# A change to a kernel

A Trainium2 kernel in Tile for eight cores. Each change is traced through the code before it is run; then its result is given, and at the end why.

## The inputs

From the reference program:

~~~python
D_MODEL = 1024
BATCH = 1
SEQ = 2048
DEPTH = 1
CTX_LEN = 256
GRID_W = 64
HG_HEADS = 8
HG_HEAD_DIM = 128
HG_WIDTH = HG_HEADS * HG_HEAD_DIM
CONV_GROUPS = 8
CONV_WIDTH = 1024
CONV_K = 3
MIX_WIDTH = HG_WIDTH + CONV_WIDTH
HG_COLS = 5 * HG_WIDTH
CONV_COLS = 4 * CONV_WIDTH
IN_COLS = HG_COLS + CONV_COLS
CHUNK = 64
EPS = 1e-6
kernel_name = 'hymba_hgrn2_shortconv_prefix_dit'
_drawn_inputs = setup_float32
def setup_float32(seed: int = 0) -> dict:
    key = jax.random.key(0)
    ks = jax.random.split(key, 13)
    f32 = jnp.float32
    x = jax.random.normal(ks[0], (BATCH, SEQ, D_MODEL), f32)
    c = jax.random.normal(ks[1], (BATCH, D_MODEL), f32)
    ctx = jax.random.normal(ks[2], (BATCH, CTX_LEN, D_MODEL), f32)
    c_ctx = jax.random.normal(ks[3], (D_MODEL,), f32)
    norm_w = 1.0 + 0.02 * jax.random.normal(ks[4], (DEPTH, D_MODEL), f32)
    w_ada = 0.5 * D_MODEL ** -0.5 * jax.random.normal(ks[5], (DEPTH, D_MODEL, 3 * D_MODEL), f32)
    b_ada = 0.02 * jax.random.normal(ks[6], (DEPTH, 3 * D_MODEL), f32)
    w_in = D_MODEL ** -0.5 * jax.random.normal(ks[7], (DEPTH, D_MODEL, IN_COLS), f32)
    hg_lb_logits = 0.1 * jax.random.normal(ks[8], (2, DEPTH + 1, HG_WIDTH), f32)
    hg_onorm_w = 1.0 + 0.02 * jax.random.normal(ks[9], (DEPTH, HG_HEAD_DIM), f32)
    conv_w = CONV_K ** -0.5 * jax.random.normal(ks[10], (DEPTH, CONV_K, CONV_WIDTH), f32)
    w_out = MIX_WIDTH ** -0.5 * jax.random.normal(ks[11], (DEPTH, MIX_WIDTH, D_MODEL), f32)
    final_norm_w = 1.0 + 0.02 * jax.random.normal(ks[12], (D_MODEL,), f32)
    return {'x': x, 'c': c, 'ctx': ctx, 'c_ctx': c_ctx, 'norm_w': norm_w, 'w_ada': w_ada,
            'b_ada': b_ada, 'w_in': w_in, 'hg_lb_logits': hg_lb_logits, 'hg_onorm_w': hg_onorm_w,
            'conv_w': conv_w, 'w_out': w_out, 'final_norm_w': final_norm_w}
def setup_float32(seed=0):
    import zlib
    import numpy as np
    out = dict(_drawn_inputs(seed))
    spreads = {}
    factors = {'ctx': 64.0,
     'c_ctx': 64.0,
     'norm_w': 6.53,
     'b_ada': 2.905,
     'hg_lb_logits': 33.684,
     'hg_onorm_w': 64.0,
     'final_norm_w': 8.357}
    for name, (base, spread) in spreads.items():
        noise = np.random.default_rng([zlib.crc32(name.encode()), seed]).standard_normal(out[name].shape)
        drawn = base * np.exp(spread * noise) if base else spread * noise
        out[name] = __import__('jax').numpy.asarray(drawn.astype(out[name].dtype))
    for name, factor in factors.items():
        out[name] = (out[name] * factor).astype(out[name].dtype)
    return out
def setup_inputs():
    return {k: jnp.asarray(v).astype(jnp.bfloat16) for k, v in setup_float32(0).items()}
~~~

## The kernel

This version passes the check below. Parts that the changes do not touch are left out, as marked.

~~~python
from concourse import mybir
import concourse.bass as bass
from concourse.masks import make_identity
from concourse.libnrt import (
    PhysicalAddress,
    get_dma_mask_from_physical,
    logical_to_physical_core_id,
)
BF = mybir.dt.bfloat16
F32 = mybir.dt.float32
I32 = mybir.dt.int32
U16 = mybir.dt.uint16
A = mybir.AluOpType
# ... lines 14 to 16 left out
GROUPS = [list(range(8))]
# ... lines 18 to 24 left out
def kernel(tc, ins, outs):
    nc = tc.nc
    out = outs[0]
    V, G, S, PE, SY = nc.vector, nc.gpsimd, nc.scalar, nc.tensor, nc.sync
    pid = SY.partition_id()
    with (
        tc.sbuf_pool(name="cst", bufs=1) as cst,
        tc.sbuf_pool(name="wk", bufs=1) as wk,
        tc.psum_pool(name="psum", bufs=2) as pp,
    ):
        def bank(tag, name, dt=F32, n=512):
            return pp.tile([128, n], dt, name=name, tag=tag)
        S.preload_act_table_set("silu_and_others")
        crow = cst.tile([16, 128], BF, name="crow")
        rows = cst.tile([19, 128], BF, name="rows")
        S.dma_start(out=crow[0:8, :], in_=ins["c"][0].rearrange("(k p) -> k p", p=128))
        SY.dma_start(out=crow[8:16, :], in_=ins["c_ctx"][:].rearrange("(k p) -> k p", p=128))
        wada = cst.tile([128, 8, 384], BF, name="wada", tag="ycv0")
        S.dma_start(out=wada[:], in_=ins["w_ada"][0].rearrange("(k p) c -> p k c", p=128))
        SY.dma_start(out=rows[16:19, :], in_=ins["b_ada"][0].rearrange("(k p) -> k p", p=128))
        G.dma_start(out=rows[0:8, :], in_=ins["norm_w"][0].rearrange("(k p) -> k p", p=128))
        G.dma_start(out=rows[8:12, :], in_=ins["hg_lb_logits"][:, :, :].rearrange("a b p -> (a b) p"))
        G.dma_start(out=rows[12:15, :], in_=ins["conv_w"][0])
        G.dma_start(out=rows[15:16, :], in_=ins["hg_onorm_w"][:, :])
        xo = [cst.tile([128, 1024], BF, name=f"xo{h}") for h in range(2)]
        xc = cst.tile([32, 1024], BF, name="xc", tag="xc")
        for h in range(2):
            for gg in range(2):
                SY.dma_start(out=xo[h][64 * gg:64 * gg + 64, :],
                             in_=ins["x"][0, bass.ds(pid * 64 + 512 * (2 * h + gg), 64), :])
        SY.dma_start(out=xc[:], in_=ins["ctx"][0, bass.ds(pid * 32, 32), :])
        W = [cst.tile([128, 8, 128], BF, name=f"W{j}", tag=f"W{j}") for j in range(9)]
        wv = ins["w_in"][0].rearrange("(k p) (j c) -> p j k c", p=128, j=9)
        wo = [None] + [cst.tile([128, 4, 1024], BF, name=f"wo{q_}") for q_ in range(1, 4)]
        wos = cst.tile([128, 3, 4, 128], BF, name="wos", tag="KT8", bufs=2)
        wos0 = cst.tile([128, 4, 128], BF, name="wos0")
        woc = ins["w_out"][0].rearrange("(q k p) c -> p q k c", p=128, k=4)
        def load_w(j, after=None):
            if after is not None:
                V.tensor_copy(out=W[j][0:1, 0, 0:1], in_=after)
            return SY.dma_start(out=W[j][:], in_=wv[:, j, :, bass.ds(pid * 128, 128)])
        load_w(2)
        ident = cst.tile([128, 128], BF, name="ident")
        make_identity(nc, ident[:])
        ones = cst.tile([128, 128], BF, name="ones")
        V.memset(ones[:], 1.0)
        mhalf = cst.tile([128, 4], F32, name="mhalf")
        V.memset(mhalf[:], -0.5)
        ip = cst.tile([128, 32], I32, name="ip")
        it = cst.tile([128, 32], I32, name="it")
        G.iota(ip[:], pattern=[[0, 32]], base=0, channel_multiplier=1)
        G.iota(it[:], pattern=[[1, 32]], base=0, channel_multiplier=0)
        V.tensor_scalar(out=ip[:], in0=ip[:], scalar1=31, scalar2=None, op0=A.bitwise_and)
        V.tensor_tensor(out=ip[:], in0=ip[:], in1=it[:], op=A.bitwise_xor)
        masks = cst.tile([128, 5, 32], U16, name="masks")
        for l in range(5):
            V.tensor_scalar(out=masks[:, l, :], in0=ip[:], scalar1=float(1 << l), scalar2=None, op0=A.is_ge)
        startup = tc.manual_schedule(engines={mybir.EngineType.PE, mybir.EngineType.Activation, mybir.EngineType.DVE})
        startup.__enter__()
        pc0 = bank("tp", "pc0", BF, 1024)
        PE.transpose(pc0[:, 0:16], crow[:, :], ident[0:16, 0:16])
        sc = cst.tile([128, 2, 8], BF, name="sc")
        S.activation(out=sc[:].rearrange("p a k -> p (a k)"), in_=pc0[:, 0:16], func=AF.Silu)
        pada = bank("tp", "pada")
        for b in range(3):
            for k in range(8):
                PE.matmul(pada[:, 2 * b:2 * b + 2], lhsT=wada[:, k, b * 128:(b + 1) * 128],
                          rhs=sc[:, :, k], start=(k == 0), stop=(k == 7))
        pcol = bank("lv", "pcol", BF, 1024)
        PE.transpose(pcol[:, 0:19], rows[:, :], ident[0:19, 0:19])
        cols = cst.tile([128, 35], F32, name="cols")
        V.tensor_copy(out=cols[:, 16:35], in_=pcol[:, 0:19])
        ada1 = cst.tile([128, 3, 2], F32, name="ada1")
        ada = cst.tile([128, 8, 6], F32, name="ada")
        V.tensor_tensor(out=ada1[:], in0=pada[:, 0:6].rearrange("p (b v) -> p b v", b=3),
                        in1=cols[:, 32:35].unsqueeze(2).broadcast_to([128, 3, 2]), op=A.add)
        load_w(3, ada1[0:1, 0, 0:1])
        hT = [cst.tile([128, 8, 512 if g < 4 else 256], BF, name=f"hT{g}", tag=f"hT{g}") for g in range(5)]
        acc = tc.collective(replica_groups=GROUPS, shared_outs=[ada[:]] + [t[:] for t in hT + wo[1:]], sems=9)
        cc = acc.__enter__()
        inc = cc.remote_dma_broadcast_einops(
            ada[:], ada1[:].rearrange("p b v -> p (b v)"), remote_sem=cc.sems[5], repeat="R p f -> S p R f")
        cc.wait_inc(cc.sems[5], inc, acquire=[ada[:]])
        ssq = cst.tile([128, 3], F32, name="ssq")
        rr = cst.tile([128, 3], F32, name="rr")
        junk = cst.tile([128, 1024], BF, name="junk")
        hs = [cst.tile([128, 8, 2, 64], BF, name=f"hs{h}", tag=f"hs{h}") for h in range(2)] + [cst.tile([128, 8, 32], BF, name="hs2")]
        def stats(h):
            n = 128 if h < 2 else 32
            x = (xo + [xc])[h]
            S.activation(out=junk[0:n, :], in_=x[:], func=AF.Square, accum_out=ssq[0:n, h:h + 1])
            sl = slice(h, h + 1)
            G.tensor_scalar(out=rr[0:n, sl], in0=ssq[0:n, sl], scalar1=1.0 / 1024, scalar2=EPS, op0=A.mult, op1=A.add)
            G.tensor_tensor(out=rr[0:n, sl], in0=rr[0:n, sl], in1=mhalf[0:n, 0:1], op=A.pow)
            dg = wk.tile([128, 128], BF, name="dg", tag="dg", bufs=2)
            V.tensor_scalar(out=dg[0:n, 0:n], in0=ident[0:n, 0:n], scalar1=rr[0:n, sl], scalar2=None, op0=A.mult)
            pts = []
            for b in range(2):
                pt = bank("pj" if h == 0 else "cj" if h == 1 else "tp", f"pt{h}b{b}")
                for k in range(4):
                    PE.matmul(pt[:, k * n:(k + 1) * n], lhsT=x[:, (4 * b + k) * 128:(4 * b + k + 1) * 128],
                              rhs=dg[0:n, 0:n], start=True, stop=True)
                pts.append(pt)
            return pts
        def evac(h, pts):
            n, v = (128, 0) if h < 2 else (32, 1)
            for k in range(8):
                i = pts[k // 4][:, (k % 4) * n:(k % 4 + 1) * n]
                if h < 2:
                    i = i.rearrange("p (g t) -> p g t", g=2)
                    o = hs[h][:, k]
                else:
                    o = hs[h][:, k, :]
                if k < 4:
                    V.tensor_scalar(out=o, in0=i, scalar1=gs[:, v, k:k + 1],
                                    scalar2=sh[:, v, k:k + 1], op0=A.mult, op1=A.add)
                else:
                    S.activation(out=o, in_=i, func=AF.Identity, scale=gs[:, v, k:k + 1], bias=sh[:, v, k:k + 1])
        def share(g):
            src = hs[g // 2][:, :, g % 2, :] if g < 4 else hs[2][:]
# ... lines 145 to 156 stand in the diff
            n = NCH[h]
            T.append([cst.tile([128, 2, 128 >> l, n], F32, name=f"T{h}{l}", tag=f"T{n}_{l}", bufs=2 if l == 7 else 1) for l in range(8)])
            th.append([T[h][0][:, d] for d in range(2)])
            T16.append([cst.tile([128, 2, 128 >> l, n], BF, name=f"Tb{h}{l}", tag=f"Tb{n}_{l}") for l in range(7)])
            K.append(cst.tile([128, 2, 128, n], BF, name=f"K{h}"))
            VT.append(cst.tile([128, n, 128], BF, name=f"VT{h}"))
            if h < 2:
                Q.append(cst.tile([128, 2, 128, n], BF, name=f"Q{h}"))
# ... lines 165 to 201 stand in the diff
            t = T16[h][l][:].rearrange("p d (b e) c -> p d b e c", e=2)
            dT, dA = d
            nb = 64 >> l
            a = x[:, dA, :, e]
            return V.tensor_tensor(out=a, in0=a,
                            in1=t[:, dT, :, 1 - e, :].unsqueeze(2).broadcast_to([128, nb, c, n]), op=A.mult)
        def update(h, l):
            scale_blocks(h, l, K[h], (0, 0), 0)
            scale_blocks(h, l, K[h], (1, 1), 1)
            if h < 2:
                scale_blocks(h, l, Q[h], (0, 1), 1)
                return scale_blocks(h, l, Q[h], (1, 0), 0)
        def interleaved(arr, l, j, ch):
            c = 1 << l
            full = arr[:]
            pstride = full.ap[0][0]
            off = full.offset + (32 * j) * 8 + ch
            return bass.AP(full.tensor, off, [[pstride, 128], [2 * c * 8, 16 // c], [128 * 8 + c * 8, 2], [8, c]])
        def merged(arr, l):
            c = 1 << l
            full = arr[:]
            x = cst.tile([128, 128, 8], BF, name="X", tag=f"hs{l % 2}")
            S.activation(
                out=x[:].rearrange("p (b e i) c -> p b e (i c)", e=2, i=c), func=AF.Copy,
                in_=bass.AP(full.tensor, full.offset,
# ... lines 227 to 233 stand in the diff
            kd = cst.tile([128, 128, 8], BF, name="kd", tag="xc")
            V.tensor_tensor(out=kd[:], in0=K[h][:, 0], in1=K[h][:, 1], op=A.add)
            ps = bank("lv", f"lvd{h}")
            for ch in range(8):
                for j in range(4):
# ... lines 239 to 250 stand in the diff
                                  rhs=interleaved(Q[h], l, j, ch), start=True, stop=True, tile_position=(0, 32 * j))
# ... lines 252 to 260 stand in the diff
                    b = slice(32 * j, 32 * j + 32)
                    o = slice(32 * (j ^ 1), 32 * (j ^ 1) + 32)
                    PE.matmul(ps[b, 32 * ch:32 * ch + 32], lhsT=K[h][:, j & 1, b, ch], rhs=Q[h][:, (j & 1) ^ 1, o, ch],
                              start=True, stop=True, tile_position=(0, 32 * j))
            for j in range(4):
                b = slice(32 * j, 32 * j + 32)
# ... lines 267 to 272 stand in the diff
                    b = slice(32 * j, 32 * j + 32)
                    e = j // 2
                    o = slice(64 * (1 - e), 64 * (1 - e) + 64)
                    PE.matmul(ps[b, 64 * ch:64 * ch + 64], lhsT=K[h][:, e, b, ch], rhs=Q[h][:, 1 - e, o, ch],
                              start=True, stop=True, tile_position=(0, 32 * j))
            for e in range(2):
# ... lines 279 to 285 stand in the diff
            for d in range(2):
                ps = bank("tp", f"kt{h}{d}", BF, 1024)
                for ch in range(n):
                    PE.transpose(ps[:, ch * 128:(ch + 1) * 128], K[h][:, d, :, ch], ident[:])
                S.activation(out=KT[h][:, d].rearrange("p c k -> p (c k)"), in_=ps[:, 0:128 * n], func=AF.Copy)
        St = [[cst.tile([128, 8, 128], BF, name=f"St{d}{h}") for h in range(2)] for d in range(2)]
        sctx = cst.tile([128, 2, 128], BF, name="sctx")
        def state(d, c):
            return St[d][c // 8][:, c % 8, :]
        def ubank(d, chunks):
            ps = bank(("tp", "pj")[d], f"u{d}c{chunks[0]}")
            for i, c in enumerate(chunks):
                h, ch = (2, c - 16) if c >= 16 else (c // 8, c % 8)
                PE.matmul(ps[:, 128 * i:128 * i + 128], lhsT=KT[h][:, d, ch, :], rhs=VT[h][:, ch, :], start=True, stop=True)
            return ps
        def decay(d, c):
            h, ch = (2, c - 16) if c >= 16 else (c // 8, c % 8)
            return T[h][7][:, d, 0, ch:ch + 1]
        def ctx_states():
            for d in range(2):
                order = ((16, 17), (17, 16))[d]
                ps = ubank(d, order)
                V.tensor_copy(out=sctx[:, d, :], in_=ps[:, 0:128])
                V.scalar_tensor_tensor(out=state(d, 0 if d == 0 else 15), in0=sctx[:, d, :], scalar=decay(d, order[1]),
                                       in1=ps[:, 128:256], op0=A.mult, op1=A.add)
        def chain(plan):
            banks = [ubank(d, ch) for d, ch in plan]
            for i in range(4):
                for (d, ch), ps in zip(plan, banks):
                    c = ch[i]
                    nx = c + 1 if d == 0 else c - 1
                    if 0 <= nx <= 15:
                        V.scalar_tensor_tensor(out=state(d, nx), in0=state(d, c), scalar=decay(d, c),
                                               in1=ps[:, 128 * i:128 * i + 128], op0=A.mult, op1=A.add)
        yhg = [cst.tile([128, 8, 128], BF, name=f"yhg{h}") for h in range(2)]
        ycv = [cst.tile([128, 8, 128], BF, name=f"ycv{h}", tag=f"ycv{h}") for h in range(2)]
        sg = [cst.tile([128, 512], BF, name=f"sg{g}", tag=f"sg{g}") for g in range(4)]
        def slot(y, g):
            return y[g // 2][:, :, 64 * (g % 2):64 * (g % 2) + 64]
        def byrank(a):
            return a.rearrange("p (r i) -> p r i", i=64)
        def outputs(g):
            h, c0 = g // 2, 4 * (g % 2)
            po = bank("lv" if g >= 2 else "pj", f"po{g}")
            for i in range(4):
                ch, c = c0 + i, 4 * g + i
                o = po[:, i * 128:(i + 1) * 128]
# ... lines 333 to 338 stand in the diff
            for i in range(4):
                PE.matmul(p2[:, i:i + 1], lhsT=sq[:, 128 * i:128 * i + 128], rhs=ones[:, 0:1], start=True, stop=True)
# ... lines 341 to 351 stand in the diff
            V.scalar_tensor_tensor(out=y1[:], in0=po[:], scalar=cols[:, 31:32], in1=rs_[:], op0=A.mult, op1=A.mult)
            V.tensor_tensor(out=slot(yhg, g), in0=byrank(y1[:]), in1=byrank(sg[g][:]), op=A.mult)
        up = [cst.tile([128, 8, 66], BF, name=f"up{i}") for i in range(2)]
        for u in up:
# ... lines 356 to 389 stand in the diff
        warm = bank("lv", "warm")
        for _ in range(10):
            PE.matmul(warm[:, 0:128], lhsT=ones[:], rhs=ones[:], start=True, stop=True)
        adav = ada[:].rearrange("p r (b v) -> p v (r b)", v=2)
        gs = cst.tile([128, 2, 8], F32, name="gs")
        sh = cst.tile([128, 2, 8], F32, name="sh")
        for v in range(2):
            V.scalar_tensor_tensor(out=gs[:, v, :], in0=adav[:, v, 8:16], scalar=1.0,
                                   in1=cols[:, 16:24], op0=A.add, op1=A.mult)
            V.tensor_copy(out=sh[:, v, :], in_=adav[:, v, 0:8])
        fa = cst.tile([128, 2], F32, name="fa")
        fb = cst.tile([128, 2], F32, name="fb")
        dl = cst.tile([128, 2], F32, name="dl")
        lg = cols[:, 24:28].rearrange("p (a b) -> p a b", b=2)
        V.tensor_tensor(out=dl[:], in0=lg[:, :, 0], in1=lg[:, :, 1], op=A.subtract)
        S.activation(out=dl[:], in_=dl[:], func=AF.Tanh, scale=0.5)
        V.tensor_scalar(out=fb[:], in0=dl[:], scalar1=-0.25, scalar2=0.25, op0=A.mult, op1=A.add)
        V.tensor_scalar(out=fa[:], in0=dl[:], scalar1=0.25, scalar2=0.75, op0=A.mult, op1=A.add)
        evac(0, p0)
        i0, i1 = share(0), share(1)
        load_w(0, hs[0][0:1, 7, 0, 0:1])
        load_w(1, hs[0][0:1, 7, 0, 0:1])
        for _ in range(36):
            PE.matmul(warm[:, 0:128], lhsT=ones[:], rhs=hs[0][:, 7].rearrange("p g t -> p (g t)"), start=True, stop=True)
        evac(1, p1)
        evac(2, p2)
        i2, i3, i4 = share(2), share(3), share(4)
        startup.__exit__(None, None, None)
        for j in (4, 7, 5, 8, 6):
            wl = load_w(j, hs[2][0:1, 7, 0:1])
        fnw = cst.tile([128, 1024], BF, name="fnw")
        V.tensor_copy(out=wos0[0:1, 0, 0:1], in_=hs[2][0:1, 7, 0:1])
        V.tensor_copy(out=wos[0:1, 0, 0, 0:1], in_=hs[2][0:1, 7, 0:1])
        for q_ in range(4):
# ... lines 424 to 508 stand in the diff
                        V.tensor_scalar(out=s2[:, 2:3], in0=s2[:, 0:1], scalar1=1.0 / 1024, scalar2=EPS, op0=A.mult, op1=A.add)
                V.tensor_scalar(out=s2[:, 3:4], in0=s2[:, 1:2], scalar1=1.0 / 1024, scalar2=s2[:, 2:3], op0=A.mult, op1=A.add)
                G.tensor_tensor(out=s2[:, 3:4], in0=s2[:, 3:4], in1=mhalf[:, 0:1], op=A.pow)
                for c in range(2):
                    cs = slice(512 * c, 512 * c + 512)
                    fo = cst.tile([128, 512], BF, name=f"fo{h}{c}", tag=f"sg{2 * h + c}")
                    V.scalar_tensor_tensor(out=fo[:], in0=pc[c][:], scalar=s2[:, 3:4], in1=fnw[:, cs], op0=A.mult, op1=A.mult)
                    r_ = fcc.sems[2 * h + c]
                    for arm in tc.SwitchCoreId([mybir.EngineType.Pool], n=128):
                        r = arm.logical % 8
                        base = arm.logical - r
                        t = logical_to_physical_core_id(base)
                        pa = PhysicalAddress.from_phys(t)
                        m = get_dma_mask_from_physical(int(arm) % 128, t)
                        fcc.remote_dma(fin[h][c][:, r, :], fo[:], remote_sem=r_, pid=pa.pnc, routing_id=pa.rid,
                                      dma_engine_mask=m)
                        if r == 0 and c == 1:
                            tot = sum(bin(get_dma_mask_from_physical(logical_to_physical_core_id(base + s), t)).count("1")
                                      for s in range(8))
                            for cc_ in range(2):
                                fcc.wait_inc(fcc.sems[2 * h + cc_], tot, acquire=[fin[h][cc_][:]])
                with tc.If(pid == 0):
                    for c in range(2):
                        for gg in range(2):
# ... lines 533 to 535 stand in the diff
~~~

## The check

Each version is built for the chip and then run in the instruction-level simulator with its race detector on. The run must end, and the outputs must be finite and agree with the reference within bounds. A version can fail by a data race, a semaphore race, a deadlock, NaN or inf, wrong values, a read of memory that it has not written, or a refusal by the build. The simulator fills memory that was never written with NaN and refuses most reads of bytes that still belong to an earlier tile. Tile gives a tile its slot at its first write; tiles of one tag take their slots in the order in which the code first writes them, while other ready work may be reordered; a deadlock over slots is found when the kernel is built. The race detector takes semaphore waits and drains, with what follows from them, as order. Queue order serves between TensorE's matmuls and transposes, except in the row-tile case below; on another engine it does not order a compute instruction's write after an earlier compute instruction's read, whatever the distance. It also counts as data races, when nothing orders them, two engines on one PSUM bank and 32-partition quadrant, reads included; two matmuls from different row tiles of one tiling mode into one bank and quadrant; and two Pool instructions in which different Q7 cores both read or both write the same 16 partitions, the cores being counted from each operand's start partition. A wait on an engine's compute instruction covers its earlier compute instructions. Most reads of SBUF or PSUM bytes last written under another tensor's name are refused, padding included.

## Change 1, to the kernel above

~~~diff
--- before.py
+++ after.py
@@ -145,12 +145,6 @@
             return cc.remote_dma_broadcast_einops(hT[g][:], src, remote_sem=cc.sems[g], repeat="R p k t -> S p k (R t)")
         def arrive(g, inc):
             cc.wait_inc(cc.sems[g], inc, acquire=[hT[g][:]])
-        def proj(j, g, tag):
-            n = 512 if g < 4 else 256
-            ps = bank(tag, f"pj{j}g{g}")
-            for k in range(8):
-                PE.matmul(ps[:, 0:n], lhsT=W[j][:, k, :], rhs=hT[g][:, k, :], start=(k == 0), stop=(k == 7))
-            return ps
         NCH = (8, 8, 2)
         th, T, T16, K, Q, q, VT = [], [], [], [], [], [], []
         for h in range(3):
@@ -165,37 +159,61 @@
                 q.append(cst.tile([128, 128, n], BF, name=f"q{h}", tag="q", bufs=2))
         def place(g):
             return (g // 2, 4 * (g % 2), 4) if g < 4 else (2, 0, 2)
-        def zproj(g):
+        pend, ready = [], []
+        def block(tag, name, steps, evac):
+            while sum(t == tag for t, _, _ in pend) > 1:
+                flush(1)
+            ps = bank(tag, name)
+            for u in steps(ps):
+                u()
+                yield
+            pend.append((tag, name, lambda: evac(ps)))
+        def flush(n=None):
+            for _ in range(len(pend) if n is None else n):
+                _, name, ev = pend.pop(0)
+                ev()
+                ready.append(name)
+        def cols_of(j, g):
+            n = 512 if g < 4 else 256
+            def steps(ps):
+                return [lambda k=k: PE.matmul(ps[:, 0:n], lhsT=W[j][:, k, :], rhs=hT[g][:, k, :],
+                                              start=(k == 0), stop=(k == 7)) for k in range(8)]
+            return steps
+        def zblock(g, d):
             h, c0, n = place(g)
-            for d in range(2):
-                ps = proj(2 + d, g, "pj")
-                S.activation(out=th[h][d][:, :, c0:c0 + n].rearrange("p t c -> p c t"),
+            def evac(ps):
+                f = th[h][d][:, :, c0:c0 + n]
+                S.activation(out=f.rearrange("p t c -> p c t"),
                              in_=ps[:, 0:128 * n].rearrange("p (c t) -> p c t", t=128), func=AF.Tanh, scale=0.5)
-                f = th[h][d][:, :, c0:c0 + n]
                 S.activation(out=f, in_=f, func=AF.Identity, scale=fb[:, d:d + 1], bias=fa[:, d:d + 1])
-        def qproj(g):
+            return block("pj", f"z{g}{d}", cols_of(2 + d, g), evac)
+        def qblock(g):
             h, c0, n = place(g)
-            ps = proj(0, g, "pj")
-            S.activation(out=q[h][:, :, c0:c0 + n].rearrange("p t c -> p c t"),
-                         in_=ps[:].rearrange("p (c t) -> p c t", t=128), func=AF.Copy)
-        def vproj(g):
+            def evac(ps):
+                S.activation(out=q[h][:, :, c0:c0 + n].rearrange("p t c -> p c t"),
+                             in_=ps[:].rearrange("p (c t) -> p c t", t=128), func=AF.Copy)
+            return block("pj", f"q{g}", cols_of(0, g), evac)
+        def vblock(g):
             h, c0, n = place(g)
-            ps = bank("pj", f"pj1g{g}")
-            for i in range(n):
-                for k in range(8):
-                    mm = PE.matmul(ps[:, i * 128:(i + 1) * 128], lhsT=hT[g][:, k, 128 * i:128 * i + 128],
-                                   rhs=W[1][:, k, :], start=(k == 0), stop=(k == 7))
-            S.activation(out=VT[h][:, c0:c0 + n, :].rearrange("p c v -> p (c v)"), in_=ps[:, 0:128 * n], func=AF.Copy)
-            return mm
-        def fprep(h):
+            def steps(ps):
+                def unit(i, k0):
+                    for k in range(k0, k0 + 4):
+                        PE.matmul(ps[:, i * 128:(i + 1) * 128], lhsT=hT[g][:, k, 128 * i:128 * i + 128],
+                                  rhs=W[1][:, k, :], start=(k == 0), stop=(k == 7))
+                return [lambda i=i, k0=k0: unit(i, k0) for i in range(n) for k0 in (0, 4)]
+            def evac(ps):
+                S.activation(out=VT[h][:, c0:c0 + n, :].rearrange("p c v -> p (c v)"), in_=ps[:, 0:128 * n], func=AF.Copy)
+            return block("pj", f"v{g}", steps, evac)
+        def kprep(h):
             for d in range(2):
                 V.tensor_scalar(out=K[h][:, d], in0=th[h][d], scalar1=-1.0, scalar2=1.0, op0=A.mult, op1=A.add)
+        def tree(h):
             for l in range(7):
-                S.activation(out=T16[h][l][:], in_=T[h][l][:], func=AF.Copy)
                 src = T[h][l][:].rearrange("p d (b e) c -> p (d b) e c", e=2)
-                node = G.tensor_tensor(out=T[h][l + 1][:].rearrange("p d b c -> p (d b) c"),
-                                       in0=src[:, :, 0, :], in1=src[:, :, 1, :], op=A.mult)
-            return node
+                G.tensor_tensor(out=T[h][l + 1][:].rearrange("p d b c -> p (d b) c"),
+                                in0=src[:, :, 0, :], in1=src[:, :, 1, :], op=A.mult)
+        def cast(h, l):
+            S.activation(out=T16[h][l][:], in_=T[h][l][:], func=AF.Copy)
         def scale_blocks(h, l, arr, d, e):
             n, c = NCH[h], 1 << l
             x = arr[:, :, :, :].rearrange("p m (b e i) c -> p m b e i c", e=2, i=c)
@@ -227,7 +245,7 @@
                             [[full.ap[0][0], 128], [2 * c * 8, 64 // c], [128 * 8 + c * 8, 2], [1, 8 * c]]))
             return x
         At = []
-        def intra(h):
+        def intra(h, nf):
             At.append(cst.tile([128, 8, 128], BF, name=f"At{h}"))
             at = At[h]
             D = wk.tile([128, 8, 32], BF, name="D", tag="D", bufs=2)
@@ -239,12 +257,15 @@
                     b = slice(32 * j, 32 * j + 32)
                     PE.matmul(ps[b, 32 * ch:32 * ch + 32], lhsT=kd[:, b, ch], rhs=q[h][:, b, ch],
                               start=True, stop=True, tile_position=(0, 32 * j))
+            x = merged(K[h], 0)
+            cast(h, 1)
             S.activation(out=D[:].rearrange("p c t -> p (c t)"), in_=ps[:, 0:256], func=AF.Copy)
             V.tensor_tensor(out=Q[h][:, 1], in0=q[h][:], in1=T16[h][0][:, 0], op=A.mult)
             V.tensor_tensor(out=Q[h][:, 0], in0=q[h][:], in1=T16[h][0][:, 1], op=A.mult)
             for l in range(5):
+                flush()
+                fill(nf)
                 ps = bank("lv", f"lv{l}h{h}")
-                x = merged(K[h], l)
                 for ch in range(8):
                     for j in range(4):
                         PE.matmul(ps[32 * j:32 * j + 32, 32 * ch:32 * ch + 32], lhsT=x[:, 32 * j:32 * j + 32, ch],
@@ -252,9 +273,16 @@
                 V.copy_predicated(out=D[:], mask=masks[:, l, :].unsqueeze(1).broadcast_to([128, 8, 32]),
                                   data=ps[:, 0:256].rearrange("p (c t) -> p c t", t=32))
                 update(h, l)
+                if l < 4:
+                    x = merged(K[h], l + 1)
+                if l < 5:
+                    cast(h, l + 2)
+                yield l
             for j in range(4):
                 b = slice(32 * j, 32 * j + 32)
                 V.tensor_copy(out=at[b, :, b], in_=D[b, :, :])
+            flush()
+            fill(nf)
             ps = bank("lv", f"lv5h{h}")
             for ch in range(8):
                 for j in range(4):
@@ -267,6 +295,9 @@
                 o = slice(32 * (j ^ 1), 32 * (j ^ 1) + 32)
                 S.activation(out=at[b, :, o], in_=ps[b, 0:256].rearrange("p (c t) -> p c t", t=32), func=AF.Copy)
             update(h, 5)
+            yield 5
+            flush()
+            fill(nf)
             ps = bank("lv", f"lv6h{h}")
             for ch in range(8):
                 for j in range(4):
@@ -279,7 +310,8 @@
                 b = slice(64 * e, 64 * e + 64)
                 o = slice(64 * (1 - e), 64 * (1 - e) + 64)
                 S.activation(out=at[b, :, o], in_=ps[b, :].rearrange("p (c t) -> p c t", t=64), func=AF.Copy)
-            return update(h, 6)
+            update(h, 6)
+            yield 6
         KT = [cst.tile([128, 2, n, 128], BF, name=f"KT{h}", tag=f"KT{n}", bufs=1 if n == 2 else 2) for h, n in enumerate(NCH)]
         def ktrans(h):
             n = NCH[h]
@@ -333,6 +365,7 @@
                 PE.matmul(o, lhsT=VT[h][:, ch, :], rhs=At[h][:, ch, :], start=True, stop=False)
                 PE.matmul(o, lhsT=state(0, c), rhs=Q[h][:, 1, :, ch], start=False, stop=False)
                 PE.matmul(o, lhsT=state(1, c), rhs=Q[h][:, 0, :, ch], start=False, stop=True)
+            yield
             sq = wk.tile([128, 512], BF, name="sq", tag="sq", bufs=2)
             S.activation(out=sq[:], in_=po[:], func=AF.Square)
             p2 = bank("tp", f"pss{g}")
@@ -341,11 +374,13 @@
             r4 = wk.tile([128, 4], F32, name="r4", tag="r4", bufs=2)
             V.tensor_scalar(out=r4[:], in0=p2[:, 0:4], scalar1=1.0 / 128, scalar2=EPS, op0=A.mult, op1=A.add)
             G.tensor_tensor(out=r4[:], in0=r4[:], in1=mhalf[:], op=A.pow)
-            pr = bank("lv" if g >= 2 else "pj", f"pr{g}")
+            yield
+            pr = bank("tp", f"pr{g}")
             d4 = wk.tile([128, 4, 128], BF, name="d4", tag="d4", bufs=1)
             for i in range(4):
                 V.tensor_scalar(out=d4[:, i, :], in0=ident[:], scalar1=r4[:, i:i + 1], scalar2=None, op0=A.mult)
             PE.matmul(pr[:], lhsT=ones[:], rhs=d4[:].rearrange("p i t -> p (i t)"), start=True, stop=True)
+            yield
             rs_ = wk.tile([128, 512], BF, name="rs_", tag="sq", bufs=2)
             S.activation(out=rs_[:], in_=pr[:], func=AF.Copy)
             y1 = wk.tile([128, 512], BF, name="y1", tag="y1", bufs=1)
@@ -356,34 +391,40 @@
             V.memset(u[:, :, 0:1], 0.0)
             V.memset(u[:, :, 65:66], 0.0)
         def conv(g):
-            ps = proj(7, g, "cj")
             cg = wk.tile([128, 512], BF, name="cg", tag="cg", bufs=2)
-            S.activation(out=cg[:], in_=ps[:], func=AF.Copy)
-            ps = proj(5, g, "cj")
+            sl = wk.tile([128, 512], BF, name="sl", tag="sl", bufs=2)
             u = up[g % 2]
-            V.tensor_tensor(out=u[:, :, 1:65], in0=ps[:].rearrange("p (r w) -> p r w", w=64),
-                            in1=cg[:].rearrange("p (r w) -> p r w", w=64), op=A.mult)
             a = [wk.tile([128, 8, 64], BF, name=f"cva{t}", tag=f"cva{t}", bufs=1) for t in range(3)]
-            for t in range(3):
-                V.tensor_scalar(out=a[t][:], in0=u[:, :, t:t + 64], scalar1=cols[:, 28 + t:29 + t], scalar2=None, op0=A.mult)
-            V.tensor_tensor(out=a[0][:], in0=a[0][:], in1=a[1][:], op=A.add)
-            V.tensor_tensor(out=a[0][:], in0=a[0][:], in1=a[2][:], op=A.add)
-            ps = proj(8, g, "cj")
-            sl = wk.tile([128, 512], BF, name="sl", tag="sl", bufs=2)
-            S.activation(out=sl[:], in_=ps[:], func=AF.Silu)
-            ps = proj(6, g, "cj")
-            bv = wk.tile([128, 512], BF, name="bv", tag="bv", bufs=2)
-            V.tensor_tensor(out=bv[:], in0=ps[:], in1=a[0][:].rearrange("p r w -> p (r w)"), op=A.mult)
-            V.tensor_tensor(out=slot(ycv, g), in0=byrank(bv[:]), in1=byrank(sl[:]), op=A.mult)
+            def e_cg(ps):
+                S.activation(out=cg[:], in_=ps[:], func=AF.Copy)
+            def e_h(ps):
+                V.tensor_tensor(out=u[:, :, 1:65], in0=ps[:].rearrange("p (r w) -> p r w", w=64),
+                                in1=cg[:].rearrange("p (r w) -> p r w", w=64), op=A.mult)
+                for t in range(3):
+                    V.tensor_scalar(out=a[t][:], in0=u[:, :, t:t + 64], scalar1=cols[:, 28 + t:29 + t], scalar2=None, op0=A.mult)
+                V.tensor_tensor(out=a[0][:], in0=a[0][:], in1=a[1][:], op=A.add)
+                V.tensor_tensor(out=a[0][:], in0=a[0][:], in1=a[2][:], op=A.add)
+            def e_gate(ps):
+                S.activation(out=sl[:], in_=ps[:], func=AF.Silu)
+            def e_bg(ps):
+                bv = wk.tile([128, 512], BF, name="bv", tag="bv", bufs=2)
+                V.tensor_tensor(out=bv[:], in0=ps[:], in1=a[0][:].rearrange("p r w -> p (r w)"), op=A.mult)
+                V.tensor_tensor(out=slot(ycv, g), in0=byrank(bv[:]), in1=byrank(sl[:]), op=A.mult)
+                if g % 2:
+                    send(1, g // 2)
+            for j, ev in ((7, e_cg), (5, e_h), (8, e_gate), (6, e_bg)):
+                yield from block("cj", f"c{j}g{g}", cols_of(j, g), ev)
         def gate(g):
-            ps = proj(4, g, "cj")
-            return S.activation(out=sg[g][:], in_=ps[:], func=AF.Silu)
+            def evac(ps):
+                S.activation(out=sg[g][:], in_=ps[:], func=AF.Silu)
+            return block("cj", f"g{g}", cols_of(4, g), evac)
         yar = [[cst.tile([128, 8, 128], BF, name=f"yar{b}{h}", tag=f"W{2 * b + h}") for h in range(2)] for b in range(2)]
-        def a2a(b, h):
-            sem = ycc.sems[2 * b + h]
-            n = ycc.remote_dma_broadcast_einops(yar[b][h][:], (yhg, ycv)[b][h][:], remote_sem=sem,
-                                                rearrange="R p S f -> S p R f")
-            ycc.wait_inc(sem, n, acquire=[yar[b][h][:]])
+        def send(b, h):
+            incs[b, h] = ycc.remote_dma_broadcast_einops(yar[b][h][:], (yhg, ycv)[b][h][:], remote_sem=ycc.sems[2 * b + h],
+                                                         rearrange="R p S f -> S p R f")
+        def recv(b, h):
+            ycc.wait_inc(ycc.sems[2 * b + h], incs[b, h], acquire=[yar[b][h][:]])
+        incs = {}
         p0 = stats(0)
         p1 = stats(1)
         p2 = stats(2)
@@ -424,85 +465,153 @@
             SY.dma_start(out=wos[:, q_ - 1] if q_ else wos0[:], in_=woc[:, q_, :, bass.ds(pid * 128, 128)])
         with tc.issue_after(wl.ins):
           SY.dma_start(out=fnw[:], in_=ins["final_norm_w"][:].unsqueeze(0).broadcast_to([128, 1024]))
-        for g, i in enumerate((i0, i1, i2, i3, i4)):
-            arrive(g, i)
-        def halfproj(h):
-            for p in (zproj, qproj, vproj):
-                p(2 * h)
-                mm = p(2 * h + 1)
-            return mm
-        mm0 = halfproj(0)
-        tree0 = fprep(0)
-        dve0 = intra(0)
-        halfproj(1)
-        zproj(4)
-        vproj(4)
-        tree1 = fprep(1)
         gcol = cst.tile([128, 1], F32, name="gcol")
         SY.dma_start(out=gcol[:], in_=ada[:].rearrange("p r f -> p (r f)")[:, bass.ds(pid * 2 + 32, 1)])
+        order = tc.manual_schedule(engines={mybir.EngineType.PE, mybir.EngineType.Activation, mybir.EngineType.Pool})
+        order.__enter__()
+        arrive(0, i0)
+        arrive(1, i1)
+        def work():
+            for g in (0, 1):
+                for d in range(2):
+                    yield from zblock(g, d)
+            for g in (0, 1):
+                yield from qblock(g)
+            for g in (0, 1):
+                yield from vblock(g)
+            for g in (2, 3):
+                for d in range(2):
+                    yield from zblock(g, d)
+            for g in (2, 3):
+                yield from qblock(g)
+            for g in (2, 3):
+                yield from vblock(g)
+            for d in range(2):
+                yield from zblock(4, d)
+            yield from vblock(4)
+            for g in (2, 3, 0, 1):
+                yield from gate(g)
+            for g in (2, 3, 0, 1):
+                yield from conv(g)
+        stream = work()
+        def fill(n):
+            for _ in range(n):
+                next(stream, None)
+        def until(name):
+            while name not in ready:
+                if not any(nm == name for _, nm, _ in pend):
+                    next(stream, None)
+                else:
+                    flush()
+        until("z11")
+        kprep(0)
+        cast(0, 0)
+        tree(0)
+        until("q1")
+        arrive(2, i2)
+        arrive(3, i3)
+        arrive(4, i4)
+        started = False
+        for l in intra(0, 6):
+            if not started and "z31" in ready:
+                started = True
+                kprep(1)
+                tree(1)
+        until("z31")
+        if not started:
+            kprep(1)
+            tree(1)
+        until("q3")
+        cast(1, 0)
         dgf = wk.tile([128, 128], BF, name="dgf")
-        with tc.issue_after(dve0.ins):
-            V.tensor_scalar(out=dgf[:], in0=ident[:], scalar1=gcol[:, 0:1], scalar2=None, op0=A.mult)
+        V.tensor_scalar(out=dgf[:], in0=ident[:], scalar1=gcol[:, 0:1], scalar2=None, op0=A.mult)
         gbc = cst.tile([128, 128], BF, name="gbc")
         pg = bank("tp", "pg")
-        with tc.issue_after(mm0.ins):
-            PE.matmul(pg[:, 0:128], lhsT=ones[:], rhs=dgf[:], start=True, stop=True)
+        PE.matmul(pg[:, 0:128], lhsT=ones[:], rhs=dgf[:], start=True, stop=True)
         S.activation(out=gbc[:], in_=pg[:, 0:128], func=AF.Copy)
-        with tc.issue_after(dve0.ins):
-            V.tensor_tensor(out=wos[:].rearrange("p q k c -> p (q k) c"), in0=wos[:].rearrange("p q k c -> p (q k) c"),
-                            in1=gbc[:].unsqueeze(1).broadcast_to([128, 12, 128]), op=A.mult)
-            V.tensor_tensor(out=wos0[:], in0=wos0[:], in1=gbc[:].unsqueeze(1).broadcast_to([128, 4, 128]), op=A.mult)
-        with tc.issue_after(tree1.ins):
-            iw = [cc.remote_dma_broadcast_einops(wo[q_][:], wos[:, q_ - 1], remote_sem=cc.sems[5 + q_],
-                                                 repeat="R p k c -> S p k (R c)") for q_ in (1, 2, 3)]
-            for q_ in (1, 2, 3):
-                cc.wait_inc(cc.sems[5 + q_], iw[q_ - 1], acquire=[wo[q_][:]])
-        acc.__exit__(None, None, None)
-        intra(1)
-        tree2 = fprep(2)
+        wo[0] = cst.tile([128, 4, 1024], BF, name="wo0", tag="T8_0")
+        ctx_done = False
+        for l in intra(1, 6):
+            if l == 0:
+                V.tensor_tensor(out=wos[:].rearrange("p q k c -> p (q k) c"), in0=wos[:].rearrange("p q k c -> p (q k) c"),
+                                in1=gbc[:].unsqueeze(1).broadcast_to([128, 12, 128]), op=A.mult)
+                V.tensor_tensor(out=wos0[:], in0=wos0[:], in1=gbc[:].unsqueeze(1).broadcast_to([128, 4, 128]), op=A.mult)
+            if not ctx_done and "v4" in ready:
+                ctx_done = True
+                kprep(2)
+                tree(2)
+                iw = [cc.remote_dma_broadcast_einops(wo[q_][:], wos[:, q_ - 1], remote_sem=cc.sems[5 + q_],
+                                                     repeat="R p k c -> S p k (R c)") for q_ in (1, 2, 3)]
+                for q_ in (1, 2, 3):
+                    cc.wait_inc(cc.sems[5 + q_], iw[q_ - 1], acquire=[wo[q_][:]])
+                acc.__exit__(None, None, None)
+                ybl = tc.collective(replica_groups=GROUPS, shared_outs=[t[:] for y in yar for t in y] + [wo[0][:]], sems=5)
+                ycc = ybl.__enter__()
+                iw0 = ycc.remote_dma_broadcast_einops(wo[0][:], wos0[:], remote_sem=ycc.sems[4], repeat="R p k c -> S p k (R c)")
+                ycc.wait_inc(ycc.sems[4], iw0, acquire=[wo[0][:]])
+        assert ctx_done
         for l in range(7):
+            cast(2, l) if l < 7 else None
             update(2, l)
+        flush()
+        fill(8)
+        ktrans(0)
+        flush()
+        fill(6)
         ktrans(2)
+        flush()
+        fill(6)
+        ktrans(1)
+        flush()
+        fill(4)
         ctx_states()
-        ktrans(0)
         chain([(0, (0, 1, 2, 3))])
+        flush()
+        fill(4)
         chain([(0, (4, 5, 6, 7))])
-        for g in (2, 3, 0, 1):
-            last = gate(g)
-        ktrans(1)
+        flush()
+        fill(4)
         chain([(1, (15, 14, 13, 12)), (0, (8, 9, 10, 11))])
+        flush()
+        fill(6)
         chain([(1, (11, 10, 9, 8)), (0, (12, 13, 14, 15))])
-        wo[0] = cst.tile([128, 4, 1024], BF, name="wo0", tag="T8_0")
-        ybl = tc.collective(replica_groups=GROUPS, shared_outs=[t[:] for y in yar for t in y] + [wo[0][:]], sems=5)
-        ycc = ybl.__enter__()
-        iw0 = ycc.remote_dma_broadcast_einops(wo[0][:], wos0[:], remote_sem=ycc.sems[4], repeat="R p k c -> S p k (R c)")
-        ycc.wait_inc(ycc.sems[4], iw0, acquire=[wo[0][:]])
-        for g in (2, 3):
-            outputs(g)
-        a2a(0, 1)
+        flush()
+        fill(6)
+        def run(gens, nf):
+            gens = list(gens)
+            while gens:
+                for it in list(gens):
+                    if next(it, "end") == "end":
+                        gens.remove(it)
+                flush()
+                fill(nf)
+        run([outputs(2), outputs(3)], 6)
+        send(0, 1)
         chain([(1, (7, 6, 5, 4))])
+        flush()
+        fill(4)
         chain([(1, (3, 2, 1, 0))])
-        for g in (1, 0):
-            outputs(g)
-        a2a(0, 0)
-        for g in (2, 3, 0, 1):
-            conv(g)
-            if g % 2:
-                a2a(1, g // 2)
+        flush()
+        fill(6)
+        run([outputs(1), outputs(0)], 6)
+        send(0, 0)
+        until("c6g1")
+        for b, h in ((1, 1), (0, 1), (0, 0), (1, 0)):
+            recv(b, h)
         ybl.__exit__(None, None, None)
         fin = [[cst.tile([128, 8, 512], BF, name=f"fin{h}{c}", tag=f"hT{2 * h + c}") for c in range(2)] for h in range(2)]
         with tc.collective(replica_groups=GROUPS, shared_outs=[fin[h][c][:] for h in range(2) for c in range(2)], sems=4) as fcc:
             for h in (1, 0):
-                pc = [bank("lv" if h else "tp", f"pc{h}{c}") for c in range(2)]
+                pc = [bank("cj" if h else "tp", f"pc{h}{c}") for c in range(2)]
                 s2 = wk.tile([128, 4], F32, name="s2", tag="s2", bufs=2)
-                for b in (1, 0):
+                for b in ((1, 0) if h else (0, 1)):
                     for c in range(2):
                         cs = slice(512 * c, 512 * c + 512)
-                        if b:
+                        if b == h:
                             PE.matmul(pc[c][:], lhsT=ident[:], rhs=xo[h][:, cs], start=True, stop=False)
                         for r in range(8):
                             PE.matmul(pc[c][:], lhsT=yar[b][h][:, r, :], rhs=wo[2 * b + r // 4][:, r % 4, cs],
-                                      start=False, stop=(b == 0 and r == 7))
+                                      start=False, stop=(b != h and r == 7))
                 for c in range(2):
                     S.activation(out=junk[:, 512 * c:512 * c + 512], in_=pc[c][:], func=AF.Square, accum_out=s2[:, c:c + 1])
                     if c == 0:
@@ -533,3 +642,4 @@
                             SY.dma_start(out=out[0, 512 * (2 * h + gg):512 * (2 * h + gg) + 512,
                                                  512 * c:512 * c + 512].rearrange("(r i) c -> i r c", i=64),
                                          in_=fin[h][c][64 * gg:64 * gg + 64, :, :])
+        order.__exit__(None, None, None)
~~~

### Trace

1. Hunks in order.
 - `proj` goes away. `zproj/qproj/vproj` become the generators `zblock/qblock/vblock` over `block`, `pend`, `flush`, `ready` (PSUM tag `pj`).
 - `fprep` splits into `kprep`, `tree`, `cast` (tags `T8_l`, `Tb8_l`, `T2_l`, `Tb2_l`).
 - `intra` becomes a generator taking `nf`. `merged` moves one level early, casts move inside, and `flush(); fill(nf)` precedes each `lv` bank.
 - `outputs` gains three yields; `pr` moves to tag `tp`.
 - `conv` and `gate` become generators on `cj`; `a2a` splits into `send` and `recv`.
 - The main body becomes one manual schedule over PE, Activation and Pool with new placement of `arrive`, `iw`, `acc` exit and `ybl` entry.
 - The final `pc` uses `cj`/`tp` and flips the `b` order for `h=0`.

2. `block` and the bank count. `while sum(t == tag ...) > 1: flush(1)` leaves at most one pending bank of the tag before `bank(tag, name)`. With `bufs=2`, a third bank's first write comes after the first bank's evacuation in code. Trip z00, z01, z10: at z10 `pend` is [z00, z01], so z00 is evacuated, then z10 takes its slot. Only one stream exists, so no other block is half open. Four tags times two is eight banks. Closed.

3. Unit numbers, one per `next`:
 - z00..z11 1-32, q0 q1 33-48, v0 v1 49-64;
 - z20..z31 65-96, q2 q3 97-112, v2 v3 113-128;
 - z40 z41 129-144, v4 145-148;
 - gates 149-180, convs 181-308.
 A block joins `pend` on the call that issues the next block's first unit.

4. Is `hT[2]` read before `arrive(2, i2)`? `until("q1")` stops at unit 49, the first of v0, which reads `hT[0]`. Unit 65 is the first read of `hT[2]`, after the three arrives. Units 1-64 use groups 0 and 1, acquired first. Closed.

5. `intra(0, 6)` fills seven times: 55, 61, 67, 73, 79, 85, 91. z31 is pended only at 97, so `started` stays False and `until("z31")` runs it to 97, then `kprep(1); tree(1)`. Is `T8_l` (one slot for `l` up to 6) free? `T[0][l]` is read by `tree(0)` and `cast(0, l)`. Casts are 0 before, 1 after the first `merged`, and 2..6 at `l = 0..4`; all precede `tree(1)`. `T[1][0]` is first written by the z20 evacuation at the flush of level 4 (z20 pended at 73), after `kprep(0)`, `cast(0, 0)` and `tree(0)`. No backward slot wait.

6. Are casts ready for `update`? `update(h, l)` reads `T16[h][l]`; `cast(h, l + 2)` at level `l` gives level 5 at l=3 and 6 at l=4, and levels 0, 1 come before the loop. `l + 2` stops at 6, the last `T16`. `Tb8_l` for half 1 follows `update(0, l)` in code. Closed.

7. `merged(K[h], l + 1)` stands after `update(h, l)`, as the old call at level `l+1` did, so it sees the same `K`. X alternates `hs0`/`hs1`; X for l+2 follows the PE reads of X for l. For half 1 the first X takes `hs0` after the level-4 matmuls of half 0. Closed.

8. `intra(1, 6)` starts at 113 because `until("q3")` pends q3 there. Fills end at 119, 125, 131, 137, 143, 149, 155. v4 is pended at call 149, in the level-5 fill, so at `yield 5` it is not ready. The level-6 `flush()` evacuates z41 (pended at 145) and v4, so at `yield 6` `"v4" in ready` holds. Does `assert ctx_done` survive? Yes, on the last yield. `kprep(2)` then reads z40 and z41, both evacuated.

9. `ybl` entry at position 155. `yar` sits on W0..W3, whose last readers are q3 (unit 112), v4 (148), z40 (136) and z41 (144): all emitted. Unit 155 is gate 2 on W4. `wo[0]` on `T8_0` follows `kprep(1)`, `tree(1)`, `cast(1, 0)`. Its early `cst.tile` call claims nothing, since the slot comes at first write.

10. Pool order: `tree(2)`, three `iw` sends, three waits, `acc` exit, `ybl` entry, `iw0`, its wait. Every core sends before it waits, and the `wos` multiplies were emitted at `l == 0`. The later Activation casts of half 2 need only `tree(2)`, ahead of the waits. The cycle suspected between Pool waits and casts is absent.

11. `KT8` has two slots: `wos`, `KT[0]`, then `KT[1]`. `ktrans(1)` comes after the `iw` sends that read `wos`. Level updates of half 2 run `cast(2, l)` then `update(2, l)` for l=0..6, before `ktrans(2)` and `ctx_states`.

12. Gates before outputs. Fills after the loop: 163, 169, 175, 179, 183, 187, 193, 199. g1 is pended at 181 and flushed by 187. So every `sg[g]` write precedes `y1 * sg`.

13. `run([outputs(2), outputs(3)], 6)`. Live banks: two `po` on `lv`, nothing else on `lv`. On `tp`: p2 of 2, p2 of 3, then pr of 2 takes the first p2's slot after `r4` read it. `sq` tag: sq2, sq3, rs_2, rs_3; each rs_ follows the PE read of its sq. `d4` and `y1`, one slot each, are consumed inside one stage before the next generator writes. For groups 1 and 0 `po` uses `pj` after the backward chain's readers. Does interleaving spoil an accumulation group? The Trainium skill's PSUM page says a first matmul clears bits of its own bank only; the fills go to `cj`. In `vblock` the four column regions of one bank run one after another, so a later `start` meets finished groups. Closed.

14. States: the chains write `state(1, 14..7)` and `state(0, 1..15)` before outputs 2 and 3, and `state(1, 6..0)` before 1 and 0. Coverage is unchanged.

15. `conv`: `cva` has one slot; `pend` is FIFO, so `e_bg(2)` precedes `e_h(3)`. `send(1, g // 2)` fires for g=3, then g=1, after both slots of that half are written, and after `ycc` exists (conv starts at 181). `until("c6g1")` reaches call 309, where the stream ends and pends c6g1, then flushes; `incs` holds all four keys before `recv`. Each send has its own semaphore, waited once, so no increment of another send can meet its wait.

16. `pc`: h=1 goes b=1 then 0, start on the identity at `b == h`, stop at b=0, r=7. h=0 goes 0 then 1, stop at b=1. Every tile is opened and closed once; `cj` is evacuated by then. `fin` on hT0..3 follows the last projection.

17. New operands: evacuations stay on Activation and VectorE; Pool gets only SBUF operands in `tree`. The GPSIMD page says Pool has no PSUM access, and none is asked. All Pool operands start at partition 0, so cores keep their own partitions. No new SBUF tile exceeds its old tag.

18. `order` spans `SwitchCoreId`, `tc.If` and collective exits. Whether the builder accepts that is not printed; nothing shown refuses it. 

19. Weighing: every slot wait, arrival and readiness flag points backward in code order. The riskiest new access is the remote write into `yar` on W0..W3 from `ybl` entry inside `intra(1)`, closed by `"v4" in ready`, which holds only after the last W0..W3 projection. No fault was found; the forecast is a pass, with remaining doubt about the builder's handling of the long manual schedule.

Verdict before the run: it passes the check (chance of passing: 79 in 100).

### Result

The version passed the check.

## Why change 1 passed

A near version deadlocked:

~~~text
concourse.bass_interp.DeadlockException: Deadlock detected!
Tile d4_1750 (needed by I-1751, InstTensorScalarPtr from kernel.py::381) is waiting for a slot of tag 'd4' (without tag= or offset=, a tile's tag is its name) of pool 'wk' (bufs=1); all of that tag's slots are held by d4_1743.
Tile pr2_1742 (needed by I-1748, InstMatmult from kernel.py::382) is waiting for a slot of tag 'lv' of pool 'psum' (bufs=2); all of that tag's slots are held by po2_1676, po3_1689.
If the tiles on a line above must be live at the same time, raise bufs= for their tag or give some of them another tag.
[cut]
~~~

From that version to this one:

~~~diff
--- before.py
+++ after.py
@@ -376,5 +376,5 @@
             G.tensor_tensor(out=r4[:], in0=r4[:], in1=mhalf[:], op=A.pow)
             yield
-            pr = bank("lv" if g >= 2 else "pj", f"pr{g}")
+            pr = bank("tp", f"pr{g}")
             d4 = wk.tile([128, 4, 128], BF, name="d4", tag="d4", bufs=1)
             for i in range(4):
~~~

The most fragile place is `run([outputs(2), outputs(3)], 6)`. `outputs` now yields, so the first round opens both `po` banks, and for `g >= 2` they take both slots of tag `lv`. Each `po` stays live until the `y1` operation, `in0=po[:]`, `in1=rs_[:]`, and `rs_` is copied from `pr`. A `pr` on `lv` would therefore need a slot that only its own result can free.

The near version asked for that, with `bank("lv" if g >= 2 else "pj", f"pr{g}")`. Its message shows the cycle: `pr2_1742` waits for `lv`, held by `po2_1676` and `po3_1689`. `I-1748`, the matmul into `pr`, also reads group 2's `d4`, so `d4_1743` stays held and `d4_1750` waits too. Tile found this while building, so no program existed.

`pr = bank("tp", f"pr{g}")` breaks the cycle. The two `tp` slots hold the `p2` banks, each freed once `r4` has read it; nothing that frees them waits on `pr`. The deciding rule, that a slot stays held until its tile's last reader, comes from the code and the message.

The kernel before the change used `lv` for both, but called `outputs` one group after another, so one `po` and one `pr` fitted two slots. In the near version groups 1 and 0 would meet the same shortage on `pj`; not run.

On a chip. No chip run of this version is shown, and a pass in the simulator leaves that open.

The trace in hindsight. The forecast was right. Step 13 decided it: both `po` on `lv`, `p2` then `pr` on `tp`, each `pr` taking a slot freed by `r4`. Step 10 is false where it lists Pool order as "three `iw` sends, three waits": `cc.wait_inc` by default executes nothing and holds no engine by itself; later accesses to the acquired buffers wait. Its conclusion survives, since every core sends before it waits and the later Activation casts of half 2 need only `tree(2)`. Step 1 is false where it says that `flush(); fill(nf)` precedes each `lv` bank: none stands before `bank("lv", f"lvd{h}")`, which is why step 5 counts seven fills for the eight `lv` banks of one `intra`. The unit and fill counts recount correctly, 308 units and fills ending at 155 and 199. Step 19 puts the greatest risk on `yar`; the near run showed it one tag away, at `pr`. Step 18 rested on unseen builder behaviour; the pass settles that the build accepts the long manual schedule.

To carry over. When sequential calls become interleaved generators, count per tag the tiles that all live generators hold at each yield, and check that no new tile needs a slot which only its own result can free.
